# Transformer block: pooling, differential attention, gates and grouped mixture of experts

A Trainium2 kernel in Tile, and a series of changes to it. Each change is traced through the code, then its result is given.

The kernel normalises 512 tokens, projects them to queries, keys, values, pool inputs and gates, and merges a causal pooling branch with differential attention. It then adds the residual and runs a 32-expert feed-forward with two experts per token. Dense matmuls split each fp32 operand into a high and a low F32R part and sum three products in PSUM. `split_to` prepares the weight pieces ahead of use, and `tick` with `after` interleaves deferred attention, pooling and routing work between matmul units. Large tiles share 21 `S` slots, row-sized tiles share 11 `T` slots, and eight `B` banks serve all matmul outputs. Tile's dependency tracking orders the engines, while `tc.manual_schedule()` keeps the code's order; experts run in pairs on 64 slots each, and a final `tc.For_i` loop handles tokens beyond that.

## The inputs

The reference program's inputs, by name, type and shape:

~~~text
x: float32 [1, 512, 1024]
norm1_g: float32 [1, 1024]
w_in: float32 [1, 1024, 4096]
pool_w: float32 [1, 4, 128, 128]
pool_scale: float32 [1, 512]
w_pool_up: float32 [1, 512, 1024]
q_norm_g: float32 [1, 64]
k_norm_g: float32 [1, 64]
lambda_q1: float32 [1, 64]
lambda_k1: float32 [1, 64]
lambda_q2: float32 [1, 64]
lambda_k2: float32 [1, 64]
subln_g: float32 [1, 128]
w_attn_up: float32 [1, 512, 1024]
w_out: float32 [1, 1024, 1024]
norm2_g: float32 [1, 1024]
w_router_group: float32 [1, 1024, 4]
b_router_group: float32 [1, 4]
w_router_expert: float32 [1, 1024, 32]
b_router_expert: float32 [1, 32]
w_expert_gate: float32 [1, 32, 1024, 512]
w_expert_up: float32 [1, 32, 1024, 512]
w_expert_down: float32 [1, 32, 512, 1024]
~~~

## The kernel

This version passes the check below.

~~~python
import math
from contextlib import ExitStack
import concourse.bass as bass
import concourse.tile as tile
from concourse import mybir
from concourse.bass import ds
from concourse._compat import with_exitstack
F32 = mybir.dt.float32
F32R = mybir.dt.float32r
BF16 = mybir.dt.bfloat16
I32 = mybir.dt.int32
U32 = mybir.dt.uint32
AF = mybir.ActivationFunctionType
OP = mybir.AluOpType
AX = mybir.AxisListType
ET = mybir.EngineType
SEQ, D = 512, 1024
NT, ND = SEQ // 128, D // 128
H, HD = 4, 64
POOL_W = (2, 4, 8, 16)
OFF_POOL, OFF_Q, OFF_K, OFF_V, OFF_GP, OFF_GA = 0, 512, 1024, 1536, 2048, 3072
NG, EPG, NE = 4, 8, 32
DE = 512
CAP = 64
NOV = 16
EPS = 1e-6
LAM_INIT = 0.8 - 0.6 * math.exp(-0.3 * 0)
NEG = -1.0e30
NBIG = 21
NSM = 11
LEAD = 6
@with_exitstack
def hybrid_block_kernel(
    ctx: ExitStack,
    tc: tile.TileContext,
    x: bass.AP,
    norm1_g: bass.AP,
    w_in: bass.AP,
    pool_w: bass.AP,
    pool_scale: bass.AP,
    w_pool_up: bass.AP,
    q_norm_g: bass.AP,
    k_norm_g: bass.AP,
    lambda_q1: bass.AP,
    lambda_k1: bass.AP,
    lambda_q2: bass.AP,
    lambda_k2: bass.AP,
    subln_g: bass.AP,
    w_attn_up: bass.AP,
    w_out: bass.AP,
    norm2_g: bass.AP,
    w_rg: bass.AP,
    b_rg: bass.AP,
    w_re: bass.AP,
    b_re: bass.AP,
    w_gate: bass.AP,
    w_up: bass.AP,
    w_down: bass.AP,
    out: bass.AP,
):
    nc = tc.nc
    x_rows = x[0]
    out_rows = out[0]
    w_in, w_pool_up, w_attn_up, w_out = w_in[0], w_pool_up[0], w_attn_up[0], w_out[0]
    w_gate, w_up, w_down = w_gate[0], w_up[0], w_down[0]
    const = ctx.enter_context(tc.tile_pool(name="const", bufs=1))
    tiny = ctx.enter_context(tc.tile_pool(name="tiny", bufs=3))
    big = ctx.enter_context(tc.tile_pool(name="big", bufs=NBIG))
    sm = ctx.enter_context(tc.tile_pool(name="sm", bufs=NSM))
    psum = ctx.enter_context(tc.tile_pool(name="psum", bufs=8, space=bass.MemoryType.PSUM))
    ctx.enter_context(tc.manual_schedule())
    names = iter(range(10 ** 6))
    def S(shape, dt=F32, name="s"):
        return big.tile(shape, dt, tag="S", name=f"{name}{next(names)}")
    def T(name="t"):
        return sm.tile([128, 528], F32, tag="T", name=f"{name}{next(names)}")
    def bank(name="b", shape=(128, 512)):
        return psum.tile(list(shape), F32, tag="B", name=f"{name}{next(names)}")
    def small(shape, tag, dt=F32, bufs=3):
        return tiny.tile(shape, dt, tag=tag, name=f"{tag}{next(names)}", bufs=bufs)
    mm = nc.tensor.matmul
    tt = nc.vector.tensor_tensor
    ts = nc.vector.tensor_scalar
    stt = nc.vector.scalar_tensor_tensor
    def f(ap):
        return ap.bitcast(F32)
    xt = [S([128, 2, D], name="x") for _ in range(2)]
    def x_tile(t):
        return xt[t // 2][:, t % 2, :]
    def load_x(t):
        nc.sync.dma_start(x_tile(t), x_rows[t * 128:(t + 1) * 128, :])
    def bcast(ap, n):
        return bass.AP(tensor=ap.tensor, offset=ap.offset, ap=[[0, 128], [1, n]])
    pieces = []
    for c0 in (OFF_Q, OFF_K, OFF_V, OFF_POOL, OFF_GP, OFF_GP + 512, OFF_GA):
        pieces += [(w_in, 0, c0), (w_in, 4, c0)]
    pieces += [(w_pool_up, 0, 0), (w_pool_up, 0, 512), (w_attn_up, 0, 0)]
    pieces += [(w_in, 0, OFF_GA + 512), (w_in, 4, OFF_GA + 512), (w_attn_up, 0, 512)]
    N_GEMM = len(pieces)
    pieces += [(w_out, k, None) for k in range(0, ND, 2)]
    staged, ready = {}, {}
    n_loaded, n_split = [0], [0]
    def stage_to(n):
        while n_loaded[0] < min(n, len(pieces)):
            i = n_loaded[0]
            w, k0, c0 = pieces[i]
            if c0 is None:
                st = S([128, 2, D], name="w")
                nc.sync.dma_start(st, w[k0 * 128:(k0 + 2) * 128, :].rearrange("(k p) c -> p k c", p=128))
            else:
                st = S([128, 4, 512], name="w")
                nc.sync.dma_start(st, w[k0 * 128:(k0 + 4) * 128, c0:c0 + 512].rearrange("(k p) c -> p k c", p=128))
            staged[i] = st
            n_loaded[0] += 1
    def split_to(n):
        while n_split[0] < min(n, 4 * len(pieces)):
            i, c = divmod(n_split[0], 4)
            wide = pieces[i][2] is None
            if c == 0:
                stage_to(i + 1)
                shape = [128, 2, D] if wide else [128, 4, 512]
                ready[i] = (S(shape, F32R, name="wh"), S(shape, F32R, name="wl"))
            hi, lo = ready[i]
            if wide:
                k, hf = divmod(c, 2)
                cs = slice(hf * 512, (hf + 1) * 512)
                src, hi, lo = staged[i][:, k, cs], hi[:, k, cs], lo[:, k, cs]
            else:
                src, hi, lo = staged[i][:, c, :], hi[:, c, :], lo[:, c, :]
            nc.scalar.copy(hi, src)
            tt(lo, src, f(hi), op=OP.subtract)
            if c == 3:
                del staged[i]
                stage_to(i + 3)
            n_split[0] += 1
    load_x(0)
    g1 = S([128, 2, D], name="g1")[:, 0, :]
    nc.sync.dma_start(g1, bcast(norm1_g, D))
    stage_to(1)
    for t in range(1, NT):
        load_x(t)
    stage_to(2)
    jp = const.tile([128, 128], F32, name="jp")
    nc.gpsimd.iota(jp, pattern=[[1, 128]], base=0, channel_multiplier=-1, allow_small_or_imprecise_dtypes=True)
    ident = const.tile([128, 128], F32, name="ident")
    ts(ident, jp, 0.0, None, op0=OP.is_equal)
    mhalf = const.tile([128, 8], F32, name="mhalf")
    nc.gpsimd.memset(mhalf, -0.5)
    def rsqrt(r, ms):
        nc.gpsimd.tensor_tensor(r, ms, mhalf[:, :ms.shape[-1]], op=OP.pow)
    qk_g = const.tile([128, 2], F32, name="qk_g")
    lam_v = const.tile([128, 4, HD], F32, name="lam_v")
    cols = const.tile([128, 8], F32, name="cols")
    wgrp = S([128, 4, 4, 128], name="wgrp")
    wr = const.tile([128, ND, NG + NE], F32, name="wr")
    br = const.tile([128, NG + NE], F32, name="br")
    for i, g in enumerate((q_norm_g, k_norm_g)):
        for m in range(2):
            nc.sync.dma_start(qk_g[m * 64:(m + 1) * 64, i:i + 1],
                              bass.AP(tensor=g.tensor, offset=g.offset, ap=[[1, 64], [1, 1]]))
    stage_to(4)
    for i, v in enumerate((lambda_q1, lambda_k1, lambda_q2, lambda_k2)):
        nc.sync.dma_start(lam_v[:, i, :], bcast(v, HD))
    nc.sync.dma_start(cols[:, 0:4], bass.AP(tensor=pool_scale.tensor, offset=pool_scale.offset,
                                            ap=[[1, 128], [128, 4]]))
    nc.sync.dma_start(cols[:, 4:5], bass.AP(tensor=subln_g.tensor, offset=subln_g.offset, ap=[[1, 128], [1, 1]]))
    nc.sync.dma_start(wgrp[:, 0], pool_w[0].rearrange("g c d -> c g d"))
    nc.sync.dma_start(wr[:, :, :NG], w_rg[0].rearrange("(c p) n -> p c n", p=128))
    nc.sync.dma_start(wr[:, :, NG:], w_re[0].rearrange("(c p) n -> p c n", p=128))
    g2c = const.tile([128, ND], F32, name="g2c")
    nc.sync.dma_start(g2c, bass.AP(tensor=norm2_g.tensor, offset=norm2_g.offset, ap=[[1, 128], [128, ND]]))
    nc.sync.dma_start(br[:, :NG], bcast(b_rg, NG))
    nc.sync.dma_start(br[:, NG:], bcast(b_re, NE))
    bias4 = S([128, H, SEQ], name="bias")
    rc = const.tile([128, 16], F32, name="rc")
    neglam = const.tile([128, 1], F32, name="neglam")
    dist = T("dist")[:, :SEQ]
    nc.gpsimd.iota(dist, pattern=[[-1, SEQ]], base=SEQ - 128, channel_multiplier=1,
                   allow_small_or_imprecise_dtypes=True)
    nc.gpsimd.affine_select(dist, dist, pattern=[[-1, SEQ]], base=SEQ - 128, channel_multiplier=1,
                            compare_op=OP.is_ge, fill=-NEG)
    nc.gpsimd.iota(rc, pattern=[[1, 16]], base=1, channel_multiplier=0, allow_small_or_imprecise_dtypes=True)
    def late_consts():
        for h in range(H):
            ts(bias4[:, h, :], dist, -(2.0 ** (-8.0 * (h + 1) / H)), None, op0=OP.mult)
        nc.vector.reciprocal(rc, rc)
        tt(wr, wr, g2c[:, :, None].to_broadcast([128, ND, NG + NE]), op=OP.mult)
        ts(qk_g[:, 0:1], qk_g[:, 0:1], HD ** -0.5, None, op0=OP.mult)
        ts(cols[:, 4:5], cols[:, 4:5], 1.0 - LAM_INIT, None, op0=OP.mult)
        lsum = const.tile([128, 2], F32, name="lsum")
        lscr = const.tile([128, HD], F32, name="lscr")
        for i in range(2):
            stt(lscr, lam_v[:, 2 * i, :], 1.0, lam_v[:, 2 * i + 1, :], op0=OP.mult, op1=OP.mult,
                accum_out=lsum[:, i:i + 1])
        nc.scalar.activation(lsum, lsum, AF.Exp)
        stt(neglam, lsum[:, 1:2], -LAM_INIT, lsum[:, 0:1], op0=OP.add, op1=OP.subtract)
    hT = [(S([128, 4, SEQ], F32R, name="hTh"), S([128, 4, SEQ], F32R, name="hTl")) for _ in range(2)]
    rst = const.tile([128, NT], F32, name="rst")
    def h_norm(t):
        xn = S([128, 2, D], name="xn")
        ss = small([128, 1], "ss")
        nc.scalar.activation(xn[:, 1, :], x_tile(t), AF.Square, accum_out=ss)
        ms = small([128, 1], "ms")
        ts(ms, ss, 1.0 / D, EPS, op0=OP.mult, op1=OP.add)
        rsqrt(rst[:, t:t + 1], ms)
        stt(xn[:, 0, :], x_tile(t), rst[:, t:t + 1], g1, op0=OP.mult, op1=OP.mult)
        return xn
    def h_transpose(t, xn):
        for half in range(2):
            p = bank("tx", (128, 4, 128))
            for j in range(4):
                c = half * 4 + j
                nc.tensor.transpose(p[:, j, :], xn[:, 0, c * 128:(c + 1) * 128], ident)
            hi, lo = hT[half]
            s = slice(t * 128, (t + 1) * 128)
            nc.scalar.copy(hi[:, :, s], p)
            tt(lo[:, :, s], p, f(hi[:, :, s]), op=OP.subtract)
    def tok_unit(b, i, kh, t, src, first, last):
        whi, wlo = ready[i]
        ahi, alo = src[kh]
        s = slice(t * 128, (t + 1) * 128)
        for k in range(4):
            mm(b, ahi[:, k, s], whi[:, k, :], start=first and k == 0, stop=False)
            mm(b, ahi[:, k, s], wlo[:, k, :], start=False, stop=False)
            mm(b, alo[:, k, s], whi[:, k, :], start=False, stop=last and k == 3)
    def ch_unit(b, i, blk, src, first, last):
        whi, wlo = ready[i]
        ahi, alo = src
        s = slice(blk * 128, (blk + 1) * 128)
        for k in range(4):
            mm(b, whi[:, k, s], ahi[:, k, :], start=first and k == 0, stop=False)
            mm(b, whi[:, k, s], alo[:, k, :], start=False, stop=False)
            mm(b, wlo[:, k, s], ahi[:, k, :], start=False, stop=last and k == 3)
    qT = S([128, H, SEQ], name="qT")
    kT = S([128, H, SEQ], name="kT")
    vv = S([128, NT, SEQ], name="v")
    def qk_norm(b):
        qs = T("qs")
        sq = T("sq")
        nc.scalar.activation(sq[:, :512], b, AF.Square)
        nc.scalar.copy(qs[:, :512], b)
        ms = small([128, 8], "ms8")
        nc.vector.tensor_reduce(ms, sq[:, :512].rearrange("p (a b) -> p a b", b=HD), axis=AX.X, op=OP.add)
        ts(ms, ms, 1.0 / HD, EPS, op0=OP.mult, op1=OP.add)
        r = small([128, 8], "r8")
        rsqrt(r, ms)
        q3 = qs[:, :512].rearrange("p (a b) -> p a b", b=HD)
        tt(q3, q3, r[:, :, None].to_broadcast([128, 8, HD]), op=OP.mult)
        return qs
    def qk_transpose(qs, which, t):
        p = bank("tq", (128, 4, 128))
        for h in range(H):
            nc.tensor.transpose(p[:, h, :], qs[:, h * 128:(h + 1) * 128], ident)
        dst = (qT, kT)[which]
        nc.scalar.mul(dst[:, :, t * 128:(t + 1) * 128], p, qk_g[:, which:which + 1])
    oT = (S([128, H, SEQ], F32R, name="oTh"), S([128, H, SEQ], F32R, name="oTl"))
    def attention():
        st = {}
        def scores(c):
            i, h = divmod(c, H)
            n = (i + 1) * 128
            bs = []
            for m in range(2):
                b = bank("qk")
                ms = slice(m * 64, (m + 1) * 64)
                mm(b[:, :n], qT[ms, h, i * 128:(i + 1) * 128], kT[ms, h, :n], start=True, stop=True)
                bs.append(b)
            mx = small([128, 2], "mx")
            nmx = small([128, 2], "nmx")
            if h == 0:
                st["s", i] = small([128, H, 2], "ssum")
            ssum = st["s", i]
            p = [T("p"), T("p")]
            for m in range(2):
                nc.vector.tensor_tensor_reduce(p[m][:, :n], bs[m][:, :n], bias4[:, h, SEQ - n:], scale=1.0,
                                               scalar=NEG, op0=OP.add, op1=OP.max, accum_out=mx[:, m:m + 1])
            ts(nmx, mx, -1.0, None, op0=OP.mult)
            for m in range(2):
                nc.scalar.activation(p[m][:, :n], p[m][:, :n], AF.Exp, bias=nmx[:, m:m + 1],
                                     accum_out=ssum[:, h, m:m + 1])
            st["p", c] = p
        def combine(c):
            i, h = divmod(c, H)
            n = (i + 1) * 128
            ssum = st["s", i]
            p0, p1 = st.pop(("p", c))
            r = small([128, 1], "r1")
            nc.vector.reciprocal(r, ssum[:, h, 1:2])
            cf = small([128, 1], "cf")
            stt(cf, r, neglam, ssum[:, h, 0:1], op0=OP.mult, op1=OP.mult)
            stt(p0[:, :n], p1[:, :n], cf, p0[:, :n], op0=OP.mult, op1=OP.add)
            st["a", c] = p0
        def transpose_a(c):
            i, h = divmod(c, H)
            a = st.pop(("a", c))
            b = bank("ta", (128, 4, 128))
            for j in range(i + 1):
                nc.tensor.transpose(b[:, j, :], a[:, j * 128:(j + 1) * 128], ident)
            aT = T("aT")
            nc.scalar.copy(aT[:, :(i + 1) * 128], b[:, :i + 1, :].rearrange("p a b -> p (a b)"))
            st["aT", c] = aT
        def av(c):
            i, h = divmod(c, H)
            if h == 0:
                st["o", i] = bank("o", (128, H, 128))
            aT = st.pop(("aT", c))
            for j in range(i + 1):
                mm(st["o", i][:, h, :], aT[:, j * 128:(j + 1) * 128], vv[:, j, h * 128:(h + 1) * 128],
                   start=j == 0, stop=j == i)
        def sub_norm(i):
            o = st.pop(("o", i))
            ssum = st.pop(("s", i))
            sq = T("osq")
            nc.scalar.activation(sq[:, :512], o.rearrange("p a b -> p (a b)"), AF.Square)
            ms = small([128, H], "oms")
            nc.vector.tensor_reduce(ms, sq[:, :512].rearrange("p (a b) -> p a b", b=128), axis=AX.X, op=OP.add)
            e = small([128, H], "oe")
            stt(e, ssum[:, :, 0], EPS, ssum[:, :, 0], op0=OP.mult, op1=OP.mult)
            stt(ms, ms, 1.0 / 128, e, op0=OP.mult, op1=OP.add)
            r = small([128, H], "or")
            rsqrt(r, ms)
            on = T("on")
            tt(on[:, :512].rearrange("p (a b) -> p a b", b=128), o, r[:, :, None].to_broadcast([128, H, 128]),
               op=OP.mult)
            st["on", i] = on
        def o_transpose(i):
            on = st.pop(("on", i))
            b = bank("to", (128, H, 128))
            for h in range(H):
                nc.tensor.transpose(b[:, h, :], on[:, h * 128:(h + 1) * 128], ident)
            s = slice(i * 128, (i + 1) * 128)
            nc.scalar.mul(oT[0][:, :, s], b, cols[:, 4:5])
            stt(oT[1][:, :, s], b, cols[:, 4:5], f(oT[0][:, :, s]), op0=OP.mult, op1=OP.subtract)
        n = NT * H
        for s in range(n + 5):
            if s - 3 >= 0 and s - 3 < n:
                av(s - 3)
            if s >= 4 and (s - 4) % H == H - 1 and s - 4 < n:
                sub_norm((s - 4) // H)
            if s >= 5 and (s - 5) % H == H - 1 and s - 5 < n:
                o_transpose((s - 5) // H)
            if 0 <= s - 2 < n:
                transpose_a(s - 2)
            if s < n:
                scores(s)
            if 0 <= s - 1 < n:
                combine(s - 1)
            yield
    yT = (S([128, 4, SEQ], F32R, name="yTh"), S([128, 4, SEQ], F32R, name="yTl"))
    def pool_group(g, b):
        w = POOL_W[g]
        PAD = 16
        u = T("u")
        nc.gpsimd.memset(u[:, :PAD], 0.0)
        nc.scalar.copy(u[:, PAD:], b)
        s = u
        k = 1
        while k < w:
            n = T("us")
            nc.gpsimd.memset(n[:, :PAD], 0.0)
            nc.gpsimd.tensor_tensor(n[:, PAD:], s[:, PAD:], s[:, PAD - k:PAD + SEQ - k], op=OP.add)
            s = n
            k *= 2
        yield
        d = T("ud")
        stt(d[:, w:SEQ], s[:, PAD + w:], 1.0 / w, u[:, PAD + w:], op0=OP.mult, op1=OP.subtract)
        tt(d[:, :w], s[:, PAD:PAD + w], rc[:, :w], op=OP.mult)
        tt(d[:, :w], d[:, :w], u[:, PAD:PAD + w], op=OP.subtract)
        yield
        p = bank("y")
        mm(p, wgrp[:, 0, g, :], d[:, :SEQ], start=True, stop=True)
        nc.scalar.mul(yT[0][:, g, :], p, cols[:, g:g + 1])
        stt(yT[1][:, g, :], p, cols[:, g:g + 1], f(yT[0][:, g, :]), op0=OP.mult, op1=OP.subtract)
        yield
    tasks = []
    unit_no = [0]
    def tick():
        unit_no[0] += 1
        u = unit_no[0]
        extra = max(0, u - 4 * (N_GEMM - 2)) if u < 4 * N_GEMM else 8
        split_to(u + LEAD + extra)
        due = [x for x in tasks if x[0] <= u]
        for x in due:
            tasks.remove(x)
        for x in due:
            x[1]()
    def after(n, fn):
        tasks.append((unit_no[0] + n, fn))
    bq = [bank("q") for _ in range(NT)]
    xn = h_norm(0)
    h_transpose(0, xn)
    split_to(4)
    for t in range(NT):
        if t + 1 < NT:
            xn = h_norm(t + 1)
        tok_unit(bq[t], 0, 0, t, hT, True, False)
        unit_no[0] += 1
        if t + 1 < NT:
            h_transpose(t + 1, xn)
        if t >= 1:
            split_to(4 + 2 * t - 1)
    late_consts()
    split_to(8)
    def qk_done(b, which, t):
        qs = qk_norm(b)
        after(4, lambda: qk_transpose(qs, which, t))
    for t in range(NT):
        tok_unit(bq[t], 1, 1, t, hT, False, True)
        qk_done(bq[t], 0, t)
        tick()
    bk = [bank("k") for _ in range(NT)]
    for kh in range(2):
        for t in range(NT):
            tok_unit(bk[t], 2 + kh, kh, t, hT, kh == 0, kh == 1)
            if kh == 1:
                qk_done(bk[t], 1, t)
            tick()
    att = attention()
    def att_step():
        for _ in att:
            after(2, att_step)
            break
    after(5, att_step)
    bv = [bank("v") for _ in range(NT)]
    for kh in range(2):
        for t in range(NT):
            tok_unit(bv[t], 4 + kh, kh, t, hT, kh == 0, kh == 1)
            if kh == 1:
                nc.scalar.copy(vv[:, t, :], bv[t])
            tick()
    def ch_group(i0, src2, evac):
        bs = [bank("g") for _ in range(4)]
        for kh in range(len(src2)):
            i = i0 + kh
            for blk in range(4):
                ch_unit(bs[blk], i, blk, src2[kh], kh == 0, kh == len(src2) - 1)
                if kh == len(src2) - 1:
                    evac(blk, bs[blk])
                tick()
    def evac_u(g, b):
        gen = pool_group(g, b)
        next(gen)
        after(4, lambda: next(gen))
        after(7, lambda: next(gen))
    ch_group(6, hT, evac_u)
    gate_raw = {}
    def evac_gate(n):
        gate_raw[n] = S([128, 4, SEQ], name="gate")
        def go(blk, b):
            nc.scalar.copy(gate_raw[n][:, blk, :], b)
        return go
    ch_group(8, hT, evac_gate(0))
    ch_group(10, hT, evac_gate(1))
    ch_group(12, hT, evac_gate(2))
    def sigmoid(n):
        for blk in range(4):
            nc.scalar.activation(gate_raw[n][:, blk, :], gate_raw[n][:, blk, :], AF.Sigmoid)
    merged = [(S([128, 4, SEQ], F32R, name="mh"), S([128, 4, SEQ], F32R, name="ml")) for _ in range(2)]
    def evac_pool(n):
        def go(blk, b):
            tt(gate_raw[n][:, blk, :], b, gate_raw[n][:, blk, :], op=OP.mult)
        return go
    def evac_attn(n):
        def go(blk, b):
            m = T("m")[:, :SEQ]
            tt(m, b, gate_raw[2 + n][:, blk, :], op=OP.mult)
            tt(m, m, gate_raw[n][:, blk, :], op=OP.add)
            hi, lo = merged[n]
            nc.scalar.copy(hi[:, blk, :], m)
            tt(lo[:, blk, :], m, f(hi[:, blk, :]), op=OP.subtract)
        return go
    sigmoid(0)
    ch_group(14, [yT], evac_pool(0))
    sigmoid(1)
    ch_group(15, [yT], evac_pool(1))
    for _ in att:
        pass
    sigmoid(2)
    ch_group(16, [oT], evac_attn(0))
    gate_raw[3] = S([128, 4, SEQ], name="gate")
    def evac_ga1(blk, b):
        nc.scalar.activation(gate_raw[3][:, blk, :], b, AF.Sigmoid)
    ch_group(17, hT, evac_ga1)
    stage_to(len(pieces))
    acc = [S([128, 2, D], name="acc") for _ in range(2)]
    def acc_t(t):
        return acc[t // 2][:, t % 2, :]
    for t in range(2):
        nc.sync.dma_start(acc[t], x_rows[t * 256:(t + 1) * 256, :].rearrange("(t p) d -> p t d", p=128))
    g2 = S([128, 2, D], name="g2")[:, 0, :]
    nc.sync.dma_start(g2, bcast(norm2_g, D))
    ch_group(19, [oT], evac_attn(1))
    ew = {}
    order = []
    for e in range(0, NE, 2):
        for w in "gud":
            for half in range(2):
                for par in range(2):
                    order.append((w, e + par, half))
    e_next = [0]
    def expert_ap(w, e, half):
        e = ds(e, 1) if isinstance(e, int) else e
        if w == "d":
            return w_down[e].rearrange("e (p j) n -> p (e j) n", j=4)[:, 2 * half:2 * half + 2, :]
        src = w_gate if w == "g" else w_up
        return src[e].rearrange("e (p j) n -> p (e j) n", j=8)[:, 4 * half:4 * half + 4, :]
    def prefetch(n):
        for _ in range(n):
            if e_next[0] < len(order):
                key = order[e_next[0]]
                e_next[0] += 1
                st = S([128, 2, 1024] if key[0] == "d" else [128, 4, 512], name="e")
                nc.sync.dma_start(st, expert_ap(*key))
                ew[key] = st
    hn = [(S([128, 2, ND, 128], F32R, name="hnh"), S([128, 2, ND, 128], F32R, name="hnl")) for _ in range(2)]
    iota_g = const.tile([128, NG], F32, name="iota_g")
    nc.gpsimd.iota(iota_g, pattern=[[-1, NG]], base=NG, channel_multiplier=0, allow_small_or_imprecise_dtypes=True)
    iota_u = const.tile([128, NE], F32, name="iota_u")
    nc.gpsimd.iota(iota_u, pattern=[[1, NE]], base=0, channel_multiplier=0, allow_small_or_imprecise_dtypes=True)
    slot1 = const.tile([128, CAP], F32, name="slot1")
    nc.gpsimd.iota(slot1, pattern=[[1, CAP]], base=1, channel_multiplier=0, allow_small_or_imprecise_dtypes=True)
    ones_b = const.tile([128, 128], BF16, name="ones_b")
    nc.gpsimd.memset(ones_b, 1.0)
    tri = const.tile([128, 128], BF16, name="tri")
    ts(tri, jp, 0.0, None, op0=OP.is_gt)
    A_b = const.tile([128, NT, NE], BF16, name="A_b")
    R1 = const.tile([128, NT, NE], F32, name="R1")
    Wst = const.tile([128, NT, NE, 2], F32R, name="Wst")
    xg = {}
    sel = {}
    def x2_half(t, hf, b):
        a = acc_t(t)[:, hf * 512:(hf + 1) * 512]
        tt(a, b, a, op=OP.add)
        if hf == 0:
            sel[t] = {"ss": small([128, 2], "ss2")}
        nc.scalar.activation(T("sq2")[:, :512], a, AF.Square, accum_out=sel[t]["ss"][:, hf:hf + 1])
    def x2_rstd(t):
        ss = sel[t]["ss"]
        ms = small([128, 1], "ms")
        tt(ms, ss[:, 0:1], ss[:, 1:2], op=OP.add)
        ts(ms, ms, 1.0 / D, EPS, op0=OP.mult, op1=OP.add)
        sel[t]["r"] = small([128, 1], "r2", bufs=4)
        rsqrt(sel[t]["r"], ms)
    def hn_scale(t):
        if t % 2 == 0:
            xg[t // 2] = S([128, 2, ND, 128], name="xg")
        v = xg[t // 2][:, t % 2]
        a, g = (z.rearrange("p (q j) -> p j q", j=ND) for z in (acc_t(t), g2))
        if t == NT - 1:
            stt(v, a, sel[t]["r"], g, op0=OP.mult, op1=OP.mult)
        else:
            nc.scalar.mul(v, a, sel[t]["r"])
            nc.gpsimd.tensor_tensor(v, v, g, op=OP.mult)
    def hn_split(t):
        hi, lo = hn[t // 2]
        v = xg[t // 2][:, t % 2]
        nc.scalar.copy(hi[:, t % 2], v)
        nc.gpsimd.tensor_tensor(lo[:, t % 2], v, f(hi[:, t % 2]), op=OP.subtract)
    def rt_transpose(t, hf):
        sel[t]["T", hf] = T("xgT")[:, :512].rearrange("p (j q) -> p j q", j=4)
        p = bank("th", (128, 4, 128))
        for j in range(4):
            c = hf * 4 + j
            nc.tensor.transpose(p[:, j, :], acc_t(t)[:, c * 128:(c + 1) * 128], ident)
        nc.scalar.copy(sel[t]["T", hf], p)
    def rt_logits(t, hf):
        if hf == 0:
            sel[t]["lgp"] = bank("lg")
        for j in range(hf * 4, hf * 4 + 4):
            mm(sel[t]["lgp"][:, :NG + NE], sel[t]["T", hf][:, j % 4, :], wr[:, j, :], start=j == 0, stop=j == ND - 1)
    def rt_select(t):
        q = sel[t]
        lg = small([128, NG + NE], "lg")
        stt(lg, q["lgp"][:, :NG + NE], q["r"], br, op0=OP.mult, op1=OP.add)
        mg = small([128, 1], "mg")
        nc.vector.tensor_reduce(mg, lg[:, :NG], axis=AX.X, op=OP.max)
        cand = small([128, NG], "cand")
        best = small([128, 1], "best")
        stt(cand, lg[:, :NG], mg, iota_g, op0=OP.is_equal, op1=OP.mult)
        nc.vector.tensor_reduce(best, cand, axis=AX.X, op=OP.max)
        pen = small([128, NG], "pen")
        ts(pen, iota_g, best, NEG, op0=OP.not_equal, op1=OP.mult)
        le = small([128, NG, EPG], "le")
        tt(le, lg[:, NG:].rearrange("p (g e) -> p g e", e=EPG), pen[:, :, None].to_broadcast([128, NG, EPG]),
           op=OP.add)
        le = le.rearrange("p g e -> p (g e)")
        top = small([128, 8], "top")
        nc.vector.max(top, le)
        idx = small([128, 8], "idx", U32)
        nc.vector.max_index(idx, top, le)
        idf = small([128, 2], "idf")
        nc.vector.tensor_copy(idf, idx[:, 0:2])
        o1 = small([128, NE], "o1")
        ts(o1, iota_u, idf[:, 0:1], None, op0=OP.is_equal)
        stt(A_b[:, t, :], iota_u, idf[:, 1:2], o1, op0=OP.is_equal, op1=OP.add)
        q["v"] = (lg, le, mg, top, idf, o1)
    def rt_rank(t):
        rk = sel[t].pop("lgp")[:, 64:64 + NE]
        for s in range(t):
            mm(rk, ones_b, A_b[:, s, :], start=s == 0, stop=False)
        mm(rk, tri, A_b[:, t, :], start=t == 0, stop=True)
        stt(R1[:, t, :], rk, 1.0, A_b[:, t, :], op0=OP.add, op1=OP.mult)
    def rt_weights(t):
        lg, le, mg, top, idf, o1 = sel[t]["v"]
        nm = small([128, 2], "nm")
        ts(nm[:, 0:1], mg, -1.0, None, op0=OP.mult)
        ts(nm[:, 1:2], top[:, 0:1], -1.0, None, op0=OP.mult)
        ex = small([128, NG + NE], "ex")
        sums = small([128, 2], "sums")
        pv = small([128, 2], "pv")
        nc.scalar.activation(ex[:, :NG], lg[:, :NG], AF.Exp, bias=nm[:, 0:1], accum_out=sums[:, 0:1])
        nc.scalar.activation(ex[:, NG:], le, AF.Exp, bias=nm[:, 1:2], accum_out=sums[:, 1:2])
        nc.scalar.activation(pv, top[:, 0:2], AF.Exp, bias=nm[:, 1:2])
        rs = small([128, 2], "rs")
        nc.vector.reciprocal(rs, sums)
        pp = small([128, 2], "pp")
        ps = small([128, 1], "ps")
        ts(pp, pv, rs[:, 1:2], None, op0=OP.mult)
        tt(ps, pp[:, 0:1], pp[:, 1:2], op=OP.add)
        rp = small([128, 1], "rp")
        nc.vector.reciprocal(rp, ps)
        ts(pp, pp, rs[:, 0:1], rp, op0=OP.mult, op1=OP.mult)
        wt = small([128, NE], "wt")
        ts(wt, o1, pp[:, 0:1], None, op0=OP.mult)
        o2 = small([128, NE], "o2")
        ts(o2, iota_u, idf[:, 1:2], pp[:, 1:2], op0=OP.is_equal, op1=OP.mult)
        tt(wt, wt, o2, op=OP.add)
        nc.vector.tensor_copy(Wst[:, t, :, 0], wt)
        tt(Wst[:, t, :, 1], wt, f(Wst[:, t, :, 0]), op=OP.subtract)
    def out_unit(b, t, hf, kq):
        s = slice(t * 128, (t + 1) * 128)
        ahi, alo = merged[kq]
        for k in range(4):
            whi, wlo = ready[N_GEMM + 2 * kq + k // 2]
            cs = slice(hf * 512, (hf + 1) * 512)
            wh, wl = whi[:, k % 2, cs], wlo[:, k % 2, cs]
            first, last = kq == 0 and k == 0, kq == 1 and k == 3
            mm(b, ahi[:, k, s], wh, start=first, stop=False)
            mm(b, ahi[:, k, s], wl, start=False, stop=False)
            mm(b, alo[:, k, s], wh, start=False, stop=last)
    def out_done(t, hf, b):
        x2_half(t, hf, b)
        if hf == 1:
            x2_rstd(t)
        if t == NT - 1 and hf == 1:
            return
        after(2, lambda: rt_transpose(t, hf))
        after(3, lambda: rt_logits(t, hf))
        if hf == 1:
            after(1, lambda: hn_scale(t))
            after(3, lambda: rt_select(t))
            after(3, lambda: hn_split(t))
            after(6, lambda: rt_rank(t))
            after(6, lambda: rt_weights(t))
            after(7, lambda: prep_P(0, t, t + 1, first))
    first = {}
    def out_proj():
        for t in range(NT):
            bs = [bank("wo") for _ in range(2)]
            for hf, kq in ((0, 0), (1, 0), (0, 1), (1, 1)) if t == 0 else ((0, 0), (0, 1), (1, 0), (1, 1)):
                out_unit(bs[hf], t, hf, kq)
                if kq == 1:
                    out_done(t, hf, bs[hf])
                tick()
        t = NT - 1
        rt_transpose(t, 1)
        rt_logits(t, 1)
        hn_scale(t)
        for x in sorted(tasks, key=lambda x: x[0]):
            x[1]()
        hn_split(t)
        rt_select(t)
        gather(first["P"], 0, t, first)
        rt_rank(t)
        prep_P(0, t, t + 1, first)
        prefetch(12)
        gather(first["P"], t, t + 1, first)
        groups[0] = (first["P"], first["x"])
        rt_weights(t)
    def make_P(P, t, col, sl):
        ne, n_slot = P.shape[2:]
        tt(P[:, t], sl[:, None, :].to_broadcast([128, ne, n_slot]),
           col[:, t, :, None].to_broadcast([128, ne, n_slot]), op=OP.is_equal)
    def gather(P, t0, t1, st):
        Pf = P.rearrange("p t e s -> p t (e s)")
        n = Pf.shape[2]
        per = 512 // n
        if t0 == 0:
            st["b"] = [bank("xg", (128, per, n)) for _ in range(ND // per)]
            st["x"] = S([128, ND, n], name="xT")
        for i, b in enumerate(st["b"]):
            for t in range(t0, t1):
                hi, lo = hn[t // 2]
                for j in range(per):
                    mm(b[:, j, :], hi[:, t % 2, i * per + j, :], Pf[:, t, :], start=t == 0 and j == 0, stop=False)
                    mm(b[:, j, :], lo[:, t % 2, i * per + j, :], Pf[:, t, :], start=False,
                       stop=t == NT - 1 and j == per - 1)
            if t1 == NT:
                (nc.scalar.copy if i % 2 else nc.vector.tensor_copy)(st["x"][:, i * per:(i + 1) * per, :], b)
        return st["x"]
    def scatter_mats(Pp, np_, e0, w):
        b = bank("tp", (128, 4, 128))
        for t in range(NT):
            nc.tensor.transpose(b[:np_, t, :], f(Pp(t)), ident)
        PT = T("PT")[:, :SEQ].bitcast(F32R)
        nc.vector.tensor_copy(PT[:np_], b[:np_].rearrange("p a b -> p (a b)"))
        bw = bank("ws")
        ne = w.shape[2]
        for t in range(NT):
            mm(bw[:np_, :2 * ne], Pp(t), w[:, t].rearrange("p e k -> p (e k)"), start=t == 0, stop=t == NT - 1)
        ws = small([128, 4], "ws")
        nc.vector.tensor_copy(ws[:np_, :2 * ne], bw[:np_, :2 * ne])
        wv = small([128, 1], "wv")
        for par in range(ne):
            s = slice(par * CAP, (par + 1) * CAP)
            tt(wv[s], ws[s, 2 * par:2 * par + 1], ws[s, 2 * par + 1:2 * par + 2], op=OP.add)
        return PT, wv
    def ffn_in(b, w, xs, halves):
        n = len(xs)
        for half in range(2):
            for k in range(4):
                j = half * 4 + k
                for par in range(n):
                    s = slice(par * CAP, (par + 1) * CAP)
                    mm(b[s, :], xs[par][:, j, :], halves[half][par][:, k, :], start=j == 0, stop=j == 7)
    def ffn_h(bg_, bu, np_):
        sg = T("sg")[:, :512]
        nc.scalar.activation(sg[:np_], bg_[:np_], AF.Silu)
        h = T("h")[:, :512].rearrange("p (j q) -> p j q", j=4)
        tt(h[:np_], bu[:np_].rearrange("p (q j) -> p j q", j=4), sg[:np_].rearrange("p (q j) -> p j q", j=4),
           op=OP.mult)
        return h
    def ffn_hT(h, np_):
        b = bank("ht", (128, 4, 128))
        for j in range(4):
            nc.tensor.transpose(b[:, j, :np_], h[:np_, j, :], ident[:np_, :np_])
        hTt = T("hT")[:, :512].rearrange("p (j q) -> p j q", j=4)
        nc.vector.tensor_copy(hTt[:, :, :np_], b[:, :, :np_])
        return hTt
    def ffn_down(hTt, halves, n):
        ys = [bank("y"), bank("y")]
        for j in range(4):
            for dh in range(2):
                for par in range(n):
                    s = slice(par * CAP, (par + 1) * CAP)
                    mm(ys[dh][s, :], hTt[:, j, s], halves[j // 2][par][:, j % 2, dh * 512:(dh + 1) * 512],
                       start=j == 0, stop=j == 3)
        return ys
    def y_split(ys, wv, np_):
        yhl = S([128, 2, D], F32R, name="yhl")
        for dh in range(2):
            s = slice(dh * 512, (dh + 1) * 512)
            nc.scalar.mul(yhl[:np_, 0, s], ys[dh][:np_], wv[:np_])
            stt(yhl[:np_, 1, s], ys[dh][:np_], wv[:np_], f(yhl[:np_, 0, s]), op0=OP.mult, op1=OP.subtract)
        return yhl
    def scatter(PT, yhl, np_, done=None):
        for t in range(NT):
            for dh in range(2):
                s = slice(dh * 512, (dh + 1) * 512)
                b = bank("sc")
                for k in range(2):
                    mm(b, PT[:np_, t * 128:(t + 1) * 128], yhl[:np_, k, s], start=k == 0, stop=k == 1)
                a = acc_t(t)[:, s]
                tt(a, b, a, op=OP.add)
            if done:
                done(t)
    def take(w, e):
        return [[ew.pop((w, e + par, half)) for par in range(2)] for half in range(2)]
    groups = {}
    def prep_P(g, t0, t1, st):
        if t0 == 0:
            st["P"] = S([128, NT, 4, CAP], F32R, name="P")
        for t in range(t0, t1):
            make_P(st["P"], t, R1[:, :, 4 * g:4 * g + 4], slot1)
    def prep_group(g):
        st = {}
        prep_P(g, 0, NT, st)
        gather(st["P"], 0, NT, st)
        groups[g] = (st["P"], st["x"])
    out_proj()
    prev = None
    def store(t):
        nc.sync.dma_start(out_rows[t * 128:(t + 1) * 128, :], acc_t(t))
    cnt = bank("cnt")
    for t in range(NT):
        mm(cnt[:, :NE], ones_b, A_b[:, t, :], start=t == 0, stop=t == NT - 1)
    nb = const.tile([128, NE], F32, name="nb")
    ts(nb, cnt[:, :NE], float(CAP), None, op0=OP.is_gt)
    for b in range(2, SEQ // CAP):
        stt(nb, cnt[:, :NE], float(b * CAP), nb, op0=OP.is_gt, op1=OP.add)
    end = const.tile([128, 2, NE], F32, name="end")
    nc.vector.tensor_copy(end[:, 0, :], nb)
    k, cur = 1, 0
    while k < NE:
        nc.vector.tensor_copy(end[:, 1 - cur, :k], end[:, cur, :k])
        tt(end[:, 1 - cur, k:], end[:, cur, k:], end[:, cur, :NE - k], op=OP.add)
        cur, k = 1 - cur, 2 * k
    iota_o = const.tile([128, NOV], F32, name="iota_o")
    nc.gpsimd.iota(iota_o, pattern=[[1, NOV]], base=0, channel_multiplier=0, allow_small_or_imprecise_dtypes=True)
    before = const.tile([128, NOV, NE], F32, name="before")
    tt(before, end[:, cur, None, :].to_broadcast([128, NOV, NE]), iota_o[:, :, None].to_broadcast([128, NOV, NE]),
       op=OP.is_le)
    ov = const.tile([128, NOV + 1], F32, name="ov")
    nc.vector.tensor_reduce(ov[:, :NOV], before, axis=AX.X, op=OP.add)
    ts(ov[:, :NOV], ov[:, :NOV], float(NE - 1), None, op0=OP.min)
    nc.vector.tensor_copy(ov[:, NOV:], end[:, cur, NE - 1:])
    ov_i = const.tile([128, NOV + 1], I32, name="ov_i")
    nc.vector.tensor_copy(ov_i, ov)
    tt(before, before, nb[:, None, :].to_broadcast([128, NOV, NE]), op=OP.mult)
    offs = const.tile([128, NOV], F32, name="offs")
    nc.vector.tensor_reduce(offs, before, axis=AX.X, op=OP.add)
    tt(offs, iota_o, offs, op=OP.subtract)
    ts(offs, offs, 1.0, float(CAP), op0=OP.add, op1=OP.mult)
    for p in range(NE // 2):
        e = 2 * p
        g = p // 2
        P, xT = groups[g]
        c0 = (p % 2) * 2 * CAP
        xs = [xT[:, :, c0 + par * CAP:c0 + (par + 1) * CAP] for par in range(2)]
        bg_ = bank("gate")
        ffn_in(bg_, "g", xs, take("g", e))
        prefetch(4)
        if prev:
            scatter(*prev)
        bu = bank("up")
        ffn_in(bu, "u", xs, take("u", e))
        prefetch(4)
        h = ffn_h(bg_, bu, 128)
        Pf = P.rearrange("p t e s -> p t (e s)")
        PT, wv = scatter_mats(lambda t: Pf[:, t, c0:c0 + 2 * CAP], 128, e, Wst[:, :, e:e + 2, :])
        if p % 2 == 1 and g + 1 < NE // 4:
            prep_group(g + 1)
        hTt = ffn_hT(h, 128)
        ys = ffn_down(hTt, take("d", e), 2)
        prefetch(4)
        yhl = y_split(ys, wv, 128)
        prev = (PT, yhl, 128)
    scatter(*prev)
    n_over = nc.values_load(ov_i[0:1, NOV:NOV + 1], min_val=0, max_val=NOV - 1)
    with tc.For_i(0, n_over, 1) as i:
        e = nc.values_load(ov_i[0:1, ds(i, 1)], min_val=0, max_val=NE - 1)
        rcol = small([128, NT], "rcol", bufs=1)
        ts(rcol, R1[:, :, ds(e, 1)].rearrange("p t o -> p (t o)"), offs[:, ds(i, 1)], None, op0=OP.subtract)
        wcol = small([128, NT, 1, 2], "wcol", F32R, bufs=1)
        nc.vector.tensor_copy(wcol, f(Wst[:, :, ds(e, 1), :]))
        tl = {}
        for w in "gud":
            tl[w] = []
            for half in range(2):
                st = S([128, 2, 1024] if w == "d" else [128, 4, 512], name="eo")
                nc.sync.dma_start(st, expert_ap(w, ds(e, 1), half))
                tl[w].append([st])
        P = S([128, NT, 1, CAP], F32R, name="P")
        for t in range(NT):
            make_P(P, t, rcol[:, :, None], slot1)
        xT = gather(P, 0, NT, {})
        bg_, bu = bank("gate"), bank("up")
        ffn_in(bg_, "g", [xT], tl["g"])
        ffn_in(bu, "u", [xT], tl["u"])
        h = ffn_h(bg_, bu, CAP)
        PT, wv = scatter_mats(lambda t: P[:, t, 0, :], CAP, 0, wcol)
        ys = ffn_down(ffn_hT(h, CAP), tl["d"], 1)
        scatter(PT, y_split(ys, wv, CAP), CAP)
    for t in range(NT):
        store(t)
_INS = ['x', 'norm1_g', 'w_in', 'pool_w', 'pool_scale', 'w_pool_up', 'q_norm_g', 'k_norm_g', 'lambda_q1', 'lambda_k1',
        'lambda_q2', 'lambda_k2', 'subln_g', 'w_attn_up', 'w_out', 'norm2_g', 'w_router_group', 'b_router_group',
        'w_router_expert', 'b_router_expert', 'w_expert_gate', 'w_expert_up', 'w_expert_down']
_OUTS = [((1, 512, 1024), 'float32')]
def kernel(**inputs):
    import numpy as _np
    import concourse.bacc as _bacc
    from concourse.bass_utils import run_bass_kernel_spmd as _run
    nc = _bacc.Bacc("TRN2", target_bir_lowering=False, num_devices=1)
    arrays, args = {}, []
    for name in _INS:
        a = _np.ascontiguousarray(inputs[name])
        arrays[f"in_{name}_dram"] = a
        args.append(nc.dram_tensor(f"in_{name}_dram", a.shape, mybir.dt.from_np(a.dtype), kind="ExternalInput").ap())
    for i, (shape, dtype) in enumerate(_OUTS):
        args.append(nc.dram_tensor(f"out_{i}_dram", shape, mybir.dt.float32, kind="ExternalOutput").ap())
    with tile.TileContext(nc) as tc:
        hybrid_block_kernel(tc, *args)
    r = _run(nc, [arrays], core_ids=[0])
    return r.results[0]["out_0_dram"]
~~~

## The check

Each version is built for the chip and then run in the instruction-level simulator with its race detector on. The run must end, and the outputs must be finite and agree with the reference within bounds. A version can fail by a data race (a PSUM bank conflict among them), a semaphore race, a deadlock, NaN or inf, wrong values, a read of memory that it has not written, or a refusal by the build. The simulator fills memory that was never written with NaN and refuses most reads of bytes that still belong to an earlier tile. Tile gives a tile its slot at its first write; tiles of one tag take their slots in the order in which the code first writes them, while other ready work may be reordered; a deadlock over slots is found when the kernel is built.

## Change 1, to the kernel above

~~~diff
--- before.py
+++ after.py
@@ -27,7 +27,7 @@
 LAM_INIT = 0.8 - 0.6 * math.exp(-0.3 * 0)
 NEG = -1.0e30
 NBIG = 21
-NSM = 11
+NSM = 13
 LEAD = 6
 @with_exitstack
 def hybrid_block_kernel(
@@ -386,9 +386,11 @@
             x[1]()
     def after(n, fn):
         tasks.append((unit_no[0] + n, fn))
+    xns = [h_norm(0)]
     bq = [bank("q") for _ in range(NT)]
-    xn = h_norm(0)
-    h_transpose(0, xn)
+    h_transpose(0, xns[0])
+    split_to(2)
+    xns.append(h_norm(1))
     split_to(4)
     for t in range(NT):
         if t + 1 < NT:
~~~

The change raises `NSM` from 11 to 13, and runs `h_norm(0)` before `bq` is made and `h_norm(1)` between `split_to(2)` and `split_to(4)`, keeping results in `xns`. Two things are to be checked: whether thirteen `T` slots fit in SBUF beside the `big`, `const` and `tiny` pools, and whether the `S` tile of `xns[1]` gets and gives up its slot without blocking later first writes.

`T` makes `[128, 528]` fp32 tiles, so a slot takes 2,112 bytes of a partition and thirteen take 27,456. The largest `S` tile is 8,192 bytes, so `NBIG = 21` takes 172,032. With tiles rounded up to 32 bytes per partition, the 29 `const` tiles need 9,376 bytes (`before` alone 2,048). The 38 `tiny` tags, most with three buffers, need 5,472.

The Trainium skill's "SBUF — State Buffer" page leaves about 208 KiB of a partition after the DMA-descriptor scratch, which is 212,992 bytes. Take away 186,880 for the three other pools and no more than 26,112 remain. Pool `sm` asks for 1,344 bytes more than that.

Before `xns[1]`, fifteen `S` tiles have been first written: two `x`, `g1`, four staged pieces, `wgrp`, `xns[0]`, four of `hT` and the pair `ready[0]`. `xns[1]` is the sixteenth of 21, and only the two writes of `h_norm(1)` touch it, so its slot comes back. That place holds, but `sm` has no room and the build must refuse.

Verdict: the build refuses it.

Result: the version was refused by the build.

~~~text
ValueError: Not enough space for pool "sm" with 26.8125 kb per partition, max_allocated=0 in MemoryType.SB. There was 25.34375 kb per partition left
  Pool allocated at kernel.py:69
  line 885, in kernel: hybrid_block_kernel(tc, *args)
~~~

## Change 2, to the kernel above

~~~diff
--- before.py
+++ after.py
@@ -27,7 +27,7 @@
 LAM_INIT = 0.8 - 0.6 * math.exp(-0.3 * 0)
 NEG = -1.0e30
 NBIG = 21
-NSM = 11
+NSM = 9
 LEAD = 6
 @with_exitstack
 def hybrid_block_kernel(
~~~

The change lowers `NSM`, the number of slots behind the `T` tag of pool `sm`, from 11 to 9. Two things are to be checked: whether nine slots hold the `u` and `us` tiles that `pool_group` keeps across four groups together with the `p` and `aT` tiles of `attention`, and whether the `qs` tiles kept from `qk_norm` until `qk_transpose` leave slots for the `T` tiles written meanwhile.

`evac_u` starts `pool_group` 0, 1 and 2 with `unit_no` at 28, 29 and 30, and queues their second stages for 32, 33 and 34. Until then each keeps `u` and its last `us`: six slots. `att_step` first fires at 21 and then every second unit, so `scores(4)` runs at 29 and `scores(5)` at 31. The two `p` tiles of `scores(4)` make eight. The `aT` of `transpose_a(3)`, written at 31, returns once `av(3)` on TensorE has read it, and the first `p` of `scores(5)` becomes the ninth.

The second `p` needs a tenth. Its `tensor_tensor_reduce` is on VectorE, which `tc.manual_schedule()` keeps in code order. Behind it stand `combine(4)`, which would free a `p`, and the three second stages, which would free `u` and `us`. The first `p` of `scores(5)` waits for `combine(5)`, which reads the missing tile. Nine holders wait on the write that waits for them.

The `qs` tiles are uninvolved: four `qs` and four `sq` make eight, and the last `qk_transpose` is at 19. The circle at `scores(5)` is a deadlock.

Verdict: it deadlocks.

Result: the version deadlocked.

~~~text
DeadlockException: Deadlock detected!
Tile p187_1005 (needed by I-1007, InstCustomDveAnt from kernel.py::275) is waiting for a slot of tag 'T' of pool 'sm' (bufs=9); all of that tag's slots are held by p166_928, p167_929, p186_1004, u157_908, u170_952, u174_977, us158_911, us172_958, us177_986.
If the tiles on a line above must be live at the same time, raise bufs= for their tag or give some of them another tag.
  line 882, in kernel: with tile.TileContext(nc) as tc:
~~~

## Change 3, to the kernel above

~~~diff
--- before.py
+++ after.py
@@ -27,7 +27,7 @@
 LAM_INIT = 0.8 - 0.6 * math.exp(-0.3 * 0)
 NEG = -1.0e30
 NBIG = 21
-NSM = 11
+NSM = 13
 LEAD = 6
 @with_exitstack
 def hybrid_block_kernel(
~~~

The change raises `NSM`, the number of slots behind the `T` tag of pool `sm`, from 11 to 13. Two things are to be checked: whether thirteen slots of 528 fp32 values per partition fit in SBUF beside the 21 `S` slots and the `const` and `tiny` pools, and whether every `T` tile is written over all the columns later read from it, whichever slot it gets.

Pool `sm` has one tag, whose tiles are 528 fp32 values, 2,112 bytes per partition. Thirteen slots come to 27,456 bytes. An `S` slot holds `[128, 2, D]` or `[128, 4, 512]` in fp32, 8,192 bytes, and 21 of them are 172,032. Rounded up to 32 bytes each, `const` sums to 9,376 bytes over 29 tiles, and `tiny` to 5,472 over 38 tags: 29 tags at 96 bytes, then `r2`, `lg`, `le`, `o1`, `ex`, `wt`, `o2`, `rcol` and `wcol`.

The three pools opened before `sm` thus claim 186,880 bytes. The "SBUF — State Buffer" page of the Trainium skill gives about 208 KiB usable per partition, 212,992 bytes, so no more than 26,112 are left. The request exceeds that by 1,344 bytes.

On contents, `u` and each `us` are written by a memset of `[:, :PAD]` and a write of `[:, PAD:]`, all 528 columns. `d` is written in `[:, w:SEQ]` and `[:, :w]`, and `p` is read only in `[:, :n]`, which was written. That place holds, yet `sm` cannot be placed and the build refuses it.

Verdict: the build refuses it.

Result: the version was refused by the build.

~~~text
ValueError: Not enough space for pool "sm" with 26.8125 kb per partition, max_allocated=0 in MemoryType.SB. There was 25.34375 kb per partition left
  Pool allocated at kernel.py:69
  line 883, in kernel: hybrid_block_kernel(tc, *args)
~~~

## Change 4, to the kernel above

~~~diff
--- before.py
+++ after.py
@@ -652,7 +652,8 @@
             after(3, lambda: hn_split(t))
             after(6, lambda: rt_rank(t))
             after(6, lambda: rt_weights(t))
-            after(7, lambda: prep_P(0, t, t + 1, first))
+            if t < NT - 2:
+                after(7, lambda: prep_part(0, t, t + 1, first))
     first = {}
     def out_proj():
         for t in range(NT):
@@ -670,12 +671,10 @@
             x[1]()
         hn_split(t)
         rt_select(t)
-        gather(first["P"], 0, t, first)
+        prep_part(0, t - 1, t, first)
         rt_rank(t)
-        prep_P(0, t, t + 1, first)
         prefetch(12)
-        gather(first["P"], t, t + 1, first)
-        groups[0] = (first["P"], first["x"])
+        prep_part(0, t, t + 1, first)
         rt_weights(t)
     def make_P(P, t, col, sl):
         ne, n_slot = P.shape[2:]
@@ -767,16 +766,16 @@
     def take(w, e):
         return [[ew.pop((w, e + par, half)) for par in range(2)] for half in range(2)]
     groups = {}
-    def prep_P(g, t0, t1, st):
+    def prep_part(g, t0, t1, st):
         if t0 == 0:
             st["P"] = S([128, NT, 4, CAP], F32R, name="P")
         for t in range(t0, t1):
             make_P(st["P"], t, R1[:, :, 4 * g:4 * g + 4], slot1)
+        gather(st["P"], t0, t1, st)
+        if t1 == NT:
+            groups[g] = (st["P"], st["x"])
     def prep_group(g):
-        st = {}
-        prep_P(g, 0, NT, st)
-        gather(st["P"], 0, NT, st)
-        groups[g] = (st["P"], st["x"])
+        prep_part(g, 0, NT, {})
     out_proj()
     prev = None
     def store(t):
~~~

The change merges `prep_P` and `gather` into `prep_part`, so group 0 is gathered token tile by token tile during `out_proj`. Two things are to be checked: whether the four `xg` banks, held from the first `prep_part`, leave enough of eight PSUM banks for `wo`, `th` and `lg`, and whether each `t` is gathered exactly once, in order, after its `rt_rank` and `hn_split`.

With `n` = 256, `gather` has `per` = 2 and takes four `xg` banks. Let U be `unit_no` on entering `out_proj`; `prep_part(0, 0, 1, first)` falls at U+10. Later bank writes meet few holders. `th` at U+11 joins `lg` of tile 1 and one `wo`: seven banks. `wo` of tile 3 joins `lg` of tiles 1 and 2: seven again. `rt_rank(1)` at U+13 frees one `lg` before the next `th`. The tail's `th` joins `lg` of tiles 2 and 3: seven. Every other bank has its evacuation earlier in the code, so eight suffice.

Tile 0 has `hn_split` at U+6, `rt_rank` at U+9 and its part at U+10. Tile 1 has them at U+10, U+13 and U+14. Tile 2 is split at U+14 and ranked in the tail's task loop, before `prep_part(0, t - 1, t, first)`. Tile 3 follows `hn_split(t)` and `rt_rank(t)`. The guard `t < NT - 2` prevents a second call for tile 2.

Each bank sets `start` only at `t == 0 and j == 0`. The Trainium skill's "PSUM — Partial Sum Buffer" page allows that for disjoint columns, so the sums are complete when `t1 == NT` evacuates them.

Verdict: it passes the check.

Result: the version passed the check.

## Change 5, to the kernel above

~~~diff
--- before.py
+++ after.py
@@ -386,9 +386,11 @@
             x[1]()
     def after(n, fn):
         tasks.append((unit_no[0] + n, fn))
+    xns = [h_norm(0)]
     bq = [bank("q") for _ in range(NT)]
-    xn = h_norm(0)
-    h_transpose(0, xn)
+    h_transpose(0, xns[0])
+    split_to(2)
+    xns.append(h_norm(1))
     split_to(4)
     for t in range(NT):
         if t + 1 < NT:
~~~

The change runs `h_norm(0)` before `bq` is made and `h_norm(1)` between `split_to(2)` and `split_to(4)`, keeping results in `xns`, while the loop keeps its own `h_norm(t + 1)`. Two things are to be checked: whether the 21 `S` slots admit the tile of `xns[1]` in first-write order, and whether `rst[:, 1:2]` and the `xn` read by `h_transpose(1, xn)` hold correct values.

Before `h_norm(0)`, eight `S` tiles have been first written: two `x`, `g1`, four staged pieces and `wgrp`. `bank` only names tiles, so moving `bq` takes no slot. Then come `xns[0]` (9), four of `hT` (13), `ready[0]` in `split_to(2)` (15), `xns[1]` (16), the loop's `xn` for tiles 1 and 2 (18), `ready[1]` (20) and `xn` for tile 3 (21). All fit with nothing released. The next pair, `ready[2]`, comes in `split_to(9)`; by then `xns[1]`, touched only by its `Square` and `stt`, and `xns[0]`, read only by `h_transpose(0, xns[0])`, can both return without waiting for any later tile.

`rst[:, 1:2]` is written by `rsqrt` in both calls of `h_norm(1)`, each time from `x_tile(1)`, so the values are equal. Tile tracks the read by the first `stt`, the second write after it and the read by the second `stt`. The loop binds `xn = h_norm(t + 1)` at `t` = 0 before `h_transpose(t + 1, xn)`, so `xn` exists and holds tile 1. The `ss` and `ms` tiles are each read once and leave their three slots. The duplicate costs work only.

Verdict: it passes the check.

Result: the version passed the check.
